# A change to a kernel

A Trainium2 kernel in raw Bass. Each change is traced through the code before it is run; then its result is given, and at the end why.

## The inputs

From the reference program:

~~~python
D_MODEL = 1024
BATCH = 1
SEQ = 1024
DEPTH = 1
DEC_BATCH = 8
DEC_SEQ = 8
PAST_LEN = 2048
PAGE_SIZE = 128
MIX_WIDTH = D_MODEL
DA_WIDTH = MIX_WIDTH // 2
DA_HEAD_DIM = 64
DA_HEADS = DA_WIDTH // (2 * DA_HEAD_DIM)
HG_WIDTH = MIX_WIDTH - DA_WIDTH
HG_EXPAND = 128
HG_HEADS = HG_WIDTH // HG_EXPAND
HG_DV = HG_WIDTH // HG_HEADS
HG_CHUNK = 64
Q_BLOCK = 128
N_GROUPS = 4
EXPERTS_PER_GROUP = 4
N_EXPERTS = N_GROUPS * EXPERTS_PER_GROUP
TOP_K_INNER = 2
EXPERT_FF = D_MODEL // 4
IN_COLS = 3 * DA_WIDTH + 4 * HG_WIDTH
EPS = 1e-6
NEG_INF = -1e30
kernel_name = "hymba_diffattn_hgrn2_hiermoe_step"
~~~

The reference program's inputs, by name, type and shape:

~~~text
x_prompt: float32 [1, 1024, 1024]
x_sample: float32 [8, 8, 1024]
cache_k: float32 [1, 160, 128, 4, 128]
cache_v: float32 [1, 160, 128, 4, 128]
state_hgrn: float32 [1, 8, 4, 128, 128]
page_table: int32 [8, 16]
norm1_w: float32 [1, 1024]
w_in: float32 [1, 1024, 3584]
q_norm_w: float32 [1, 64]
k_norm_w: float32 [1, 64]
lambda_q1: float32 [1, 64]
lambda_k1: float32 [1, 64]
lambda_q2: float32 [1, 64]
lambda_k2: float32 [1, 64]
subln_w: float32 [1, 128]
hg_lb: float32 [2, 512]
hg_norm_w: float32 [1, 128]
w_out: float32 [1, 1024, 1024]
norm2_w: float32 [1, 1024]
w_router_grp: float32 [1, 1024, 4]
b_router_grp: float32 [1, 4]
w_router_exp: float32 [1, 1024, 16]
b_router_exp: float32 [1, 16]
w_gate: float32 [1, 16, 1024, 256]
w_up: float32 [1, 16, 1024, 256]
w_down: float32 [1, 16, 256, 1024]
~~~

## The kernel

This version passes the check below. Parts that the changes do not touch are left out, as marked.

~~~python
from contextlib import ExitStack
import concourse.bass as bass
from concourse import mybir
F32 = mybir.dt.float32
I32 = mybir.dt.int32
U8 = mybir.dt.uint8
ALU = mybir.AluOpType
ACT = mybir.ActivationFunctionType
AX = mybir.AxisListType
D = 1024
KD = D // 128
SEQ = 1024
NT = SEQ // 128
DB, DS = 8, 8
NS = DB * DS
TOK = SEQ + NS
TILES = NT + 1
GROUPS = [(0, 384), (384, 384), (768, 320)]
HEADS = 4
PAGE = 128
PAGES = 16
PG = 4
NPG = PAGES // PG
NE, NG, EG = 16, 4, 4
# ... lines 25 to 37 left out
class Steps:
    def __init__(self, eng, sem):
        self.eng, self.sem, self.n, self.turn, self.per = eng, sem, 0, 0, 0
    def __call__(self, ins):
        ins.then_inc(self.sem, 1)
        self.n += 1
    def wait(self):
        self.eng.wait_ge(self.sem, self.turn * self.per + self.n)
    def begin(self, turn, per):
        self.turn, self.per, self.start = turn, per, self.n
# ... lines 48 to 58 left out
        sb = lambda n, s, dt=F32: ctx.enter_context(nc.sbuf_tensor(n, s, dt))
        m.ident = sb("ident", [128, 128])
# ... lines 61 to 80 left out
        m.ps = ctx.enter_context(nc.psum_tensor("ps", [128, 8, 512], F32))
# ... lines 82 to 99 left out
    sb = lambda n, s, dt=F32: ctx.enter_context(nc.sbuf_tensor(n, s, dt))
    made = []
    def sem(n):
        made.append(ctx.enter_context(nc.semaphore(n)))
        return made[-1]
    sem.made = made
# ... lines 106 to 111 left out
def norm_phase(nc, a, m):
    with ExitStack() as ctx:
        sb, sem = scope(nc, ctx)
# ... lines 115 to 150 left out
        def _(pool):
# ... lines 152 to 156 left out
            step.wait()
# ... lines 158 to 161 left out
            step.wait()
            step(pool.memset(m.halves[0:64, 0:64], 1.0 / 64))
            step.wait()
            step(pool.memset(m.halves[64:128, 64:128], 1.0 / 64))
            step.wait()
        POOL_ALL = 11
        @block.sync
        def _(sp):
# ... lines 170 to 185 left out
        def _(act):
            step = Steps(act, act_step)
            def scale_tile(t, u, n, turn):
                act.wait_ge(x_in[u], turn * 16 + 16)
                step(act.activation(junk[0:n, :], xb[0:n, u, :], ACT.Square, accum_out=ss[0:n, u:u + 1]))
                step.wait()
                step(act.activation(rs[0:n, u:u + 1], ss[0:n, u:u + 1], ACT.Ln, scale=1.0 / D, bias=m.eps[0:n, :]))
                step.wait()
                step(act.activation(rs[0:n, u:u + 1], rs[0:n, u:u + 1], ACT.Exp, scale=-0.5))
                step.wait()
                if not isinstance(t, int) or t >= 2:
                    act.wait_ge(transposed, (t - 1) * 2)
                act.activation(xs[0:n, u, :], xb[0:n, u, :], ACT.Copy, scale=rs[0:n, u:u + 1]).then_inc(xs_ready, 1)
# ... lines 199 to 212 left out
        def _(pe):
# ... lines 214 to 231 left out
        def _(dve):
# ... lines 233 to 240 left out
            step.wait()
# ... lines 242 to 244 left out
            step.wait()
            dve.sem_inc(small, 1)
# ... lines 247 to 260 left out
            step.wait()
            step(dve.tensor_scalar(m.coef[:, 1:2], prod[:, 0, 0:1], LAM_INIT, None, ALU.subtract))
            step(dve.reciprocal(hm[:, :], hs[:, :]))
            step.wait()
            step(dve.tensor_tensor(m.lb[:, :], hb[:, 0, :], hm[:, :], ALU.mult))
            step.wait()
            step(dve.tensor_scalar(m.lb1[:, :], m.lb[:, :], -1.0, 1.0, ALU.mult, ALU.add))
            step.wait()
def attention_phase(nc, a, out, m):
    w_in_d = a.w_in[0, :, :].rearrange("(k p) c -> p k c", p=128)
    with ExitStack() as ctx:
        sb, sem = scope(nc, ctx)
# ... lines 273 to 277 left out
        P = sb("a_P", [128, 2, SEQ])
        A = sb("a_A", [128, SEQ])
        AT = sb("a_AT", [128, SEQ])
# ... lines 281 to 294 left out
        kt_done, kt_ready = sem("a_kt_done"), sem("a_kt_ready")
        stored = sem("a_stored")
        saved = sem("a_saved")
        scored, max_ready, exp_done = sem("a_scored"), sem("a_max_ready"), sem("a_exp_done")
        a_ready, at_done, at_ready, av_done = sem("a_a_ready"), sem("a_at_done"), sem("a_at_ready"), sem("a_av_done")
# ... lines 300 to 306 left out
        def _(sp):
# ... lines 308 to 311 left out
            sp.sem_inc(stored, 1)
            with sp.Fori(0, HEADS) as h:
                for n, w in enumerate((wq, wk, wv)):
                    sp.wait_ge(projected[n] if n < 2 else v8_done, h + 1)
                    sp.dma_start(w[:, :, :], w_in_d[:, :, bass.ds(h * 128 + n * 512, 128)]).then_inc(w_in[n], 16)
# ... lines 317 to 319 left out
                sp.wait_ge(kt_ready, h + 1)
# ... lines 321 to 324 left out
        def _(pool):
            for s in old_sems:
                pool.sem_clear(s)
            pool.sem_inc(saved, 1)
# ... lines 329 to 339 left out
        def _(pe):
# ... lines 341 to 356 left out
            for s in (*projected, v8_done, at_done):
                pe.sem_inc(s, 1)
            with pe.Fori(0, HEADS) as h:
# ... lines 360 to 378 left out
                last.then_inc(kt_done, 1)
                pe.wait_ge(kt_ready, h + 1)
                def score(i):
                    L = (i + 1) * 128
                    for mm in range(2):
                        if i:
                            pe.wait_ge(exp_done, h * 16 + 2 * i - 1 + mm)
                        for c in range(0, L, 512):
                            w0 = min(512, L - c)
                            last = pe.matmul(m.ps[:, 2 * mm + c // 512, 0:w0],
                                             qT[64 * mm:64 * mm + 64, i * 128:i * 128 + 128],
                                             kT[64 * mm:64 * mm + 64, c:c + w0], start=True, stop=True)
                        last.then_inc(scored, 1)
                score(0)
                for i in range(NT):
# ... lines 394 to 396 left out
                    if i:
                        pe.wait_ge(at_ready, h * NT + i)
# ... lines 399 to 401 left out
                    last.then_inc(at_done, 1)
                    pe.wait_ge(at_ready, h * NT + i + 1)
# ... lines 404 to 406 left out
                    last.then_inc(av_done, 1)
# ... lines 408 to 412 left out
        def _(act):
            step = Steps(act, act_step)
            act.sem_inc(o_read, 1)
            load_ln_exp(nc, act)
            with act.Fori(0, HEADS) as h:
                step.begin(h, 2)
                for n, (z, s, banks) in enumerate(((zq, sq, (0, 1, 2)), (zk, sk, (3, 4, 5)))):
                    act.wait_ge(projected[n], h + 1 + 1)
                    for (c0, w0), b in zip(GROUPS, banks):
                        act.activation(z[:, c0:c0 + w0], m.ps[:, b, 0:w0], ACT.Copy)
                        last = act.activation(s[:, c0:c0 + w0], m.ps[:, b, 0:w0], ACT.Square)
                    last.then_inc(squared[n], 1)
                for n, (rr, banks) in enumerate(((rq, (0, 1, 2)), (rk, (3, 4, 5)))):
# ... lines 426 to 431 left out
                def exps(i):
                    L = (i + 1) * 128
                    for mm in range(2):
                        act.wait_ge(max_ready, h * 16 + 2 * i + mm + 1)
                        act.activation(P[:, mm, 0:L], flat[:, 1024 * mm:1024 * mm + L], ACT.Exp,
                                       bias=nmx[:, mm:mm + 1], accum_out=l[:, mm:mm + 1]).then_inc(exp_done, 1)
                exps(0)
                for i in range(NT):
                    act.wait_ge(at_done, h * NT + i + 1 + 1)
                    L = (i + 1) * 128
                    act.activation(AT[:, 0:L], flat[:, 2048:2048 + L], ACT.Copy).then_inc(at_ready, 1)
                    if i + 1 < NT:
                        exps(i + 1)
                act.wait_ge(av_done, h * NT + NT)
                act.wait_ge(head_done, h + 1)
                for g in range(2):
                    step(act.activation(oT[:, g * 512:g * 512 + 512], m.ps[:, 6 + g, :], ACT.Copy))
# ... lines 449 to 458 left out
        def _(dve):
            step = Steps(dve, dve_step)
            dve.sem_inc(head_done, 1)
            with dve.Fori(0, HEADS) as h:
                step.begin(h, 44)
# ... lines 464 to 474 left out
                dve.wait_ge(kt_done, h + 1)
                for g in range(2):
                    step(dve.tensor_copy(kt[:, 4 * g:4 * g + 4, :], m.ps[:, 3 + g, :].rearrange("p (t e) -> p t e", t=4)))
                dve.tensor_copy(kt[0:NS, NT, :], m.ps[0:NS, 5, 0:128]).then_inc(kt_ready, 1)
                def maxes(i):
                    L = (i + 1) * 128
                    for mm in range(2):
                        dve.wait_ge(scored, h * 16 + 2 * i + mm + 1)
                        d = flat[:, 1024 * mm + L - 128:1024 * mm + L]
                        step(dve.tensor_tensor(d, d, m.causal[:, :], ALU.add))
                        step.wait()
# ... lines 486 to 488 left out
                for i in range(NT):
                    L = (i + 1) * 128
                    dve.wait_ge(exp_done, h * 16 + 2 * i + 2)
                    step(dve.reciprocal(r[:, :], l[:, :]))
                    step.wait()
                    step(dve.tensor_tensor(r[:, :], r[:, :], m.coef[:, :], ALU.mult))
                    step.wait()
                    dve.wait_ge(at_done, h * NT + i + 1)
                    step(dve.tensor_scalar(A[:, 0:L], P[:, 0, 0:L], r[:, 0:1], None, ALU.mult))
                    step.wait()
                    dve.scalar_tensor_tensor(A[:, 0:L], P[:, 1, 0:L], r[:, 1:2], A[:, 0:L],
# ... lines 500 to 506 left out
def hgrn_phase(nc, a, out, m):
# ... lines 508 to 512 left out
    with ExitStack() as ctx:
        sb, sem = scope(nc, ctx)
# ... lines 515 to 521 left out
        bmask = sb("h_bmask", [NS, DB])
# ... lines 523 to 525 left out
        E = sb("h_E", [128, 2, TOK])
        X = sb("h_X", [128, 2, TOK])
        AT = sb("h_AT", [128, TILES, 128])
        v = sb("h_v", [128, TILES, 128])
        ket = sb("h_ket", [128, TILES, 128])
        eB = sb("h_eB", [128, NT + DB])
        S = sb("h_S", [128, NT + 1, 128])
        Ss = sb("h_Ss", [128, DB, 128])
        Sn = sb("h_Sn", [128, DB, 128])
        vblk = sb("h_vblk", [NS, DB, 128])
# ... lines 536 to 542 left out
        sub_done, exp_done, x_ready, level_done, level_read = (sem(f"h_{n}") for n in (
            "sub_done", "exp_done", "x_ready", "level_done", "level_read"))
# ... lines 545 to 550 left out
        gate, gate_pool = sem("h_gate"), sem("h_gate_pool")
# ... lines 552 to 563 left out
        def _(sp):
            state = a.state_hgrn[0, :, :, :, :].rearrange("b h k v -> h k b v")
            new = out.hgrn_sample[0, :, :, :, :].rearrange("b h k v -> h k b v")
            sp.sem_inc(stored, 1)
            with sp.Fori(0, HEADS) as h:
                for n in ORDER:
                    sp.wait_ge(v8_done if n == "v" else projected[n], h + 1)
                    sp.dma_start(w[n][:, :, :], w_in_d[:, :, bass.ds(h * 128 + FIRST[n], 128)]).then_inc(w_in[n], 16)
# ... lines 572 to 578 left out
        def _(pool):
# ... lines 580 to 587 left out
            pool.memset(keep[:, SEQ:TOK].rearrange("p (n c) -> p n c", c=DS)[:, :, 0:1], 0.0).then_inc(iota_done, 1)
            with pool.Fori(0, HEADS) as h:
                pool.wait_ge(o_done, h + 1)
                pool.sem_inc(gate_pool, 1)
                pool.memset(AT[:, :, :], 0.0).then_inc(at_zero, 1)
# ... lines 593 to 597 left out
                for lv in range(LEVELS):
                    u = lv % 2
                    pool.wait_ge(exp_done, h * LEVELS + lv + 1)
                    if lv >= 2:
                        pool.wait_ge(level_done, h * NL + lv - 1)
                    ke, _, _ = halves(kk, lv)
                    _, qo, _ = halves(q, lv)
                    ee, eo, _ = halves(E[:, u, :], lv)
                    xe, xo, _ = halves(X[:, u, :], lv)
# ... lines 607 to 609 left out
        def _(pe):
# ... lines 611 to 621 left out
            for s in (*projected.values(), v8_done, o_done):
                pe.sem_inc(s, 1)
            with pe.Fori(0, HEADS) as h:
# ... lines 625 to 640 left out
                for t in range(TILES):
                    last = pe.transpose(flat[0:rows(t), (3072 + t * 128 if t < NT else 2560):(3200 + t * 128 if t < NT else 2688)],
                                        kd[:, cols(t)], m.ident[:, :])
# ... lines 644 to 672 left out
                for t in range(NT):
                    o = flat[:, t * 128:t * 128 + 128]
                    pe.matmul(o, S[:, t, :], qe[:, cols(t)], start=True, stop=False)
                    pe.matmul(o, v[:, t, :], AT[:, t, :], start=False, stop=True)
                for n in range(DB):
                    pe.matmul(m.ps[:, 2, n * DS:n * DS + DS], Ss[:, n, :], qe[:, SEQ + n * DS:SEQ + n * DS + DS],
                              start=(n == 0), stop=False, skip_group_check=True)
                last = pe.matmul(m.ps[:, 2, 0:NS], v[0:NS, NT, :], AT[0:NS, NT, 0:NS], start=False, stop=True,
# ... lines 681 to 687 left out
        def _(act):
            OG = ((0, 0, 512), (1, 512, 512), (2, 1024, NS))
            act.sem_inc(o_read, 1)
            with act.Fori(0, HEADS) as h:
# ... lines 692 to 704 left out
                bs = b[:, SEQ:TOK].rearrange("p (n c) -> p n c", c=DS)[:, :, DS - 1:DS]
                act.activation(eB[:, 0:NT].unsqueeze(2), bp, ACT.Exp)
                act.activation(eB[:, NT:NT + DB].unsqueeze(2), bs, ACT.Exp)
# ... lines 708 to 710 left out
                for lv in range(LEVELS):
                    wd = TOK if lv < SAMPLE_LEVELS else SEQ
                    act.wait_ge(sub_done, h * LEVELS + lv + 1)
                    act.activation(E[:, lv % 2, 0:wd], E[:, lv % 2, 0:wd], ACT.Exp).then_inc(exp_done, 1)
                act.wait_ge(o_done, h + 1 + 1)
                act.wait_ge(head_done, h + 1)
                for bk, s0, n0 in OG:
                    act.activation(oT[:, s0:s0 + n0], m.ps[:, bk, 0:n0], ACT.Copy)
# ... lines 719 to 721 left out
                for bk, (_, s0, n0) in zip((3, 6, 7), OG):
# ... lines 723 to 727 left out
        def _(dve):
# ... lines 729 to 733 left out
            setup.wait()
            setup(dve.tensor_scalar(sh[:, :], si[:, :], 3, None, ALU.logical_shift_right))
            setup.wait()
            setup(dve.tensor_tensor(bmask[:, :], sh[0:NS, 0:DB], ti[0:NS, 0:DB], ALU.is_equal))
            setup.wait()
            for lv in range(LEVELS):
                setup(dve.tensor_scalar(sh[:, :], xi[:, :], lv, None, ALU.logical_shift_right))
                setup.wait()
                setup(dve.scalar_tensor_tensor(mask[:, lv, :], sh[:, :], 1, gt[:, :], ALU.is_equal, ALU.mult))
                setup.wait()
            step = Steps(dve, dve_step)
            dve.sem_inc(head_done, 1)
            dve.sem_inc(mixed, 1)
            with dve.Fori(0, HEADS) as h:
                step.begin(h, 19)
                dve.wait_ge(sig["f"], h + 1)
                step(dve.tensor_scalar(f[:, :], f[:, :], m.lb1[:, bass.ds(h, 1)], m.lb[:, bass.ds(h, 1)], ALU.mult, ALU.add))
                step.wait()
                dve.sem_inc(f_ready, 1)
# ... lines 753 to 756 left out
                for c0, c1, c in ((0, SEQ, 128), (SEQ, TOK, DS)):
# ... lines 758 to 761 left out
                def subs(lv):
# ... lines 763 to 765 left out
                    ee, eo, _ = halves(E[:, lv % 2, :], lv)
                    dve.tensor_tensor(ee, br, be, ALU.subtract)
                    dve.tensor_tensor(eo, bo, br, ALU.subtract).then_inc(sub_done, 1)
                def collect(lv):
                    dve.wait_ge(level_done, h * NL + lv + 1)
                    if lv:
                        dve.wait_ge(level_read, h * NL + lv)
                    dve.sem_inc(gate, 1)
                    u = lv % 2
                    mk = mask[:, lv, :].unsqueeze(1).to_broadcast([128, 4, 128])
                    for g2 in range(2):
                        last = dve.copy_predicated(AT[:, 4 * g2:4 * g2 + 4, :], mk,
                                                   m.ps[:, 2 * u + g2, :].rearrange("p (t n) -> p t n", t=4))
                    if lv in SL:
                        last = dve.copy_predicated(AT[0:NS, NT, 0:NS], mask[0:NS, lv, 0:NS], m.ps[0:NS, 4 + u, 0:NS])
                    last.then_inc(level_read, 1)
# ... lines 782 to 797 left out
                step.wait()
                dve.tensor_tensor(vblk[:, :, :], v[0:NS, NT, :].unsqueeze(1).to_broadcast([NS, DB, 128]),
                                  bmask[:, :].unsqueeze(2).to_broadcast([NS, DB, 128]), ALU.mult).then_inc(v8_ready, 1)
# ... lines 801 to 805 left out
                collect(0)
# ... lines 807 to 810 left out
                for t in range(NT):
                    ins = dve.scalar_tensor_tensor(S[:, t + 1, :], S[:, t, :], eB[:, t:t + 1],
                                                   flat[:, 3072 + t * 128:3200 + t * 128], ALU.mult, ALU.add)
                    step(ins)
                    step.wait()
                dve.sem_inc(s_ready, 1)
                for lv in range(1, NL):
                    collect(lv)
# ... lines 819 to 822 left out
                for n in range(DB):
                    step(dve.scalar_tensor_tensor(Sn[:, n, :], Ss[:, n, :], eB[:, NT + n:NT + n + 1],
                                                  flat[:, 2048 + n * 128:2176 + n * 128], ALU.mult, ALU.add))
                step.wait()
                dve.sem_inc(s_ready, 1)
                dve.wait_ge(ro_ready, h + 1)
                dve.scalar_tensor_tensor(oT[:, :], oT[:, :], m.hgw[:, :], ro[:, :], ALU.mult, ALU.mult).then_inc(head_done, 1)
                dve.wait_ge(head_done, h + 1 + 1)
                dve.tensor_tensor(m.mixT[:, bass.ds(h + HEADS, 1), :].squeeze(1), oT[:, :], g[:, :], ALU.mult).then_inc(mixed, 1)
                step.end(HEADS)
def decode_phase(nc, a, out, m):
    KEYS = PAGES * PAGE
    with ExitStack() as ctx:
        sb, sem = scope(nc, ctx)
        pt = sb("d_pt", [1, DB * PAGES], I32)
        K = sb("d_K", [128, 2, PG, 512])
        V = sb("d_V", [128, 2, PAGES, 512])
        Vn = sb("d_Vn", [DS, 2, 512])
        sN = sb("d_sN", [128, DS])
        KT = sb("d_KT", [128, 2, HEADS, PG * PAGE])
# ... lines 843 to 850 stand in the diff
        C = sb("d_C", [128, 2, 32])
        cmask = sb("d_cmask", [128, DS])
        pr = sb("d_pr", [128, 1], I32)
        tq = sb("d_tq", [128, 1], I32)
        tk = sb("d_tk", [128, DS], I32)
        tqf = sb("d_tqf", [128, 1])
        mx = sb("d_mx", [128, 2])
        nmx = sb("d_nmx", [128, 1])
        l = sb("d_l", [128, 2])
        r = sb("d_r", [128, 1])
        oS = sb("d_oS", [128, HEADS, NS])
        so = sb("d_so", [128, HEADS, NS])
        ro = sb("d_ro", [128, HEADS, NS])
        gate = sem("d_gate")
# ... lines 865 to 877 stand in the diff
        block = ctx.enter_context(nc.Block())
# ... lines 879 to 885 stand in the diff
            with eng.Fori(0, DB // 2 - 1) as i:
                unit(i * 2 + 1, 1, i)
                unit(i * 2 + 2, 0, i)
            unit(DB - 1, 1, DB // 2 - 1)
        @block.sync
        def _(sp):
            sp.dma_start(pt[:, :], a.page_table.rearrange("(o b) n -> o (b n)", o=1)).then_inc(pt_in, 16)
            sp.wait_ge(pt_in, 16)
            def load(b, u, early):
                for g in range(NPG):
                    s = g % 2
                    _, pages = nc.values_load_multi_w_load_instructions(
                        pt[0:1, bass.ds(b * PAGES + g * PG, PG)], engines=[mybir.EngineType.SP], min_val=0,
# ... lines 899 to 905 stand in the diff
                            sp.sem_inc(gate, 1)
                        sp.dma_start(K[:, s, j, :], kc[page, :, :]).then_inc(k_in[s], 16)
                        sp.dma_start(V[:, u, g * PG + j, :], vc[page, :, :]).then_inc(v_in[u], 16)
                sp.dma_start(Vn[:, u, :], out.v_sample[0, b, :, :, :].rearrange("t h e -> t (h e)")).then_inc(v_in[u], 16)
            load(0, 0, True)
            load(1, 1, True)
            with sp.Fori(1, DB // 2) as i:
                for u in range(2):
                    load(i * 2 + u, u, False)
        @block.gpsimd
        def _(pool):
            pool.memset(pat0[:, :], 0.0).then_inc(iota_done, 1)
            pool.memset(pat1[:, :], 0.0).then_inc(iota_done, 1)
            pool.iota(pr[:, :], [[0, 1]], base=0, channel_multiplier=1).then_inc(iota_done, 1)
            pool.iota(tk[:, :], [[1, DS]], base=0, channel_multiplier=0).then_inc(iota_done, 1)
            pool.wait_ge(iota_done, 4)
            for p, base in ((pat0, 0), (pat1, -DS)):
                v = p[:, :].rearrange("p (h t) -> p h t", h=HEADS)
                pool.affine_select(out=v, in_=v, compare_op=ALU.not_equal, fill=1.0, base=base,
# ... lines 925 to 997 stand in the diff
            mean = m.ps[:, 0, 0:HEADS * NS].rearrange("p (h t) -> p h t", h=HEADS)
            act.activation(ro[:, :, :], mean, ACT.Ln, bias=m.eps[:, :]).then_inc(o_read, 1)
            act.wait_ge(o_read, 1)
            act.activation(ro[:, :, :], ro[:, :, :], ACT.Exp, scale=-0.5).then_inc(ro_ready, 1)
        @block.vector
        def _(dve):
            setup = Steps(dve, setup_step)
            dve.wait_ge(iota_done, 6)
            setup(dve.tensor_scalar(tq[:, :], pr[:, :], DS - 1, None, ALU.bitwise_and))
            setup(dve.scalar_tensor_tensor(pat[:, :], pat1[:, :], m.coef[:, 1:2], pat0[:, :], ALU.mult, ALU.add))
            setup.wait()
            setup(dve.tensor_copy(tqf[:, :], tq[:, :]))
            setup.wait()
# ... lines 1011 to 1058 stand in the diff
def mix_phase(nc, a, m):
    NR = NG + NE
    with ExitStack() as ctx:
        sb, sem = scope(nc, ctx)
        wo = sb("m_wo", [128, KD, D])
        wr = sb("m_wr", [128, KD, NR])
        br = sb("m_br", [128, NR])
        xb = sb("m_xb", [128, 2, D])
        hs = sb("m_hs", [128, 2, D])
        ss = sb("m_ss", [128, 2])
        LG = sb("m_LG", [128, TILES, NR])
        place = sb("m_place", [128, TILES, EG])
        gm, gz, tm, v1, v2, w1, w2 = (sb(f"m_{n}", [128, TILES]) for n in ("gm", "gz", "tm", "v1", "v2", "w1", "w2"))
        t4, ohg, oh1, oh2, es, ge = (sb(f"m_{n}", [128, TILES, EG]) for n in ("t4", "ohg", "oh1", "oh2", "es", "ge"))
# ... lines 1073 to 1075 left out
        before = sb("m_before", [128, 128])
# ... lines 1077 to 1094 left out
        shifted, exp_done, v_diff, exp2_done = (sem(f"m_{n}") for n in ("shifted", "exp_done", "v_diff", "exp2_done"))
# ... lines 1096 to 1104 left out
        def _(sp):
# ... lines 1106 to 1131 left out
        def _(pool):
            step = Steps(pool, pool_step)
            def do(ins):
                step(ins)
                step.wait()
            do(pool.memset(LG[:, :, :], 0.0))
            for e in range(EG):
                do(pool.memset(place[:, :, e:e + 1], float(EG - e)))
# ... lines 1140 to 1152 left out
            for p in (m.pos1, m.pos2):
                for t in range(TILES):
                    n = rows(t)
                    pool.indirect_dma_start(m.slot_rows, bass.IndirectOffsetOnAxis(ap=p[0:n, t:t + 1], axis=0),
# ... lines 1157 to 1160 left out
        def _(pe):
            def project(t):
                u, n = t % 2, rows(t)
                for b in range(2):
# ... lines 1165 to 1168 left out
                    for k in range(KD):
                        ins = pe.matmul(m.ps[0:n, 2 * u + b, :], m.mixT[:, k, cols(t)], wo[:, k, b * 512:b * 512 + 512],
                                        start=(k == 0), stop=(k == KD - 1))
                    ins.then_inc(mixed, 1)
            def route(t):
                u, n = t % 2, rows(t)
                pe.wait_ge(hs_ready, t + 1)
                for b in range(2):
                    if t >= 1:
                        pe.wait_ge(evacuated, 2 * (t - 1) + b + 1)
                    for c in range(4):
                        k = 4 * b + c
                        ins = pe.transpose(m.ps[:, 4 + b, c * 128:c * 128 + n], hs[0:n, u, k * 128:k * 128 + 128],
                                           m.ident[0:n, 0:n])
                    ins.then_inc(transposed, 1)
# ... lines 1184 to 1188 left out
                for k in range(KD):
                    ins = pe.matmul(m.ps[0:n, 6 + u, 0:NR], m.xT[:, k, cols(t)], wr[:, k, :],
                                    start=(k == 0), stop=(k == KD - 1))
                ins.then_inc(routed, 1)
# ... lines 1193 to 1197 left out
            def turn_rows():
                pe.wait_ge(rows_in, 16)
                pe.transpose(m.ps[:, 2, 0:SLOTS], rows_t[:, :], m.ident[0:SLOTS, 0:SLOTS]).then_inc(rows_done, 1)
# ... lines 1201 to 1208 left out
        def _(act):
            load_ln_exp(nc, act)
            step = Steps(act, act_step)
            for t in range(TILES):
# ... lines 1213 to 1218 left out
                step.wait()
                step(act.activation(ss[0:n, u:u + 1], ss[0:n, u:u + 1], ACT.Ln, scale=1.0 / D, bias=m.eps[0:n, :]))
                step.wait()
                step(act.activation(ss[0:n, u:u + 1], ss[0:n, u:u + 1], ACT.Exp, scale=-0.5))
                step.wait()
                act.activation(hs[0:n, u, :], m.Y[0:n, t, :], ACT.Copy, scale=ss[0:n, u:u + 1]).then_inc(hs_ready, 1)
            act.wait_ge(shifted, 1)
            act.activation(t4[:, :, :], t4[:, :, :], ACT.Exp).then_inc(exp_done, 1)
# ... lines 1227 to 1229 left out
        def _(dve):
# ... lines 1231 to 1255 left out
            def do(ins):
                step(ins)
                step.wait()
            def first_max(oh, x, mx):
                do(dve.tensor_reduce(mx[:, :], x, AX.X, ALU.max))
                do(dve.tensor_tensor(oh[:, :, :], x, wide(mx), ALU.is_equal))
                do(dve.tensor_tensor(oh[:, :, :], oh[:, :, :], place[:, :, :], ALU.mult))
                do(dve.tensor_reduce(tm[:, :], oh[:, :, :], AX.X, ALU.max))
                do(dve.tensor_tensor(oh[:, :, :], place[:, :, :], wide(tm), ALU.is_equal))
# ... lines 1265 to 1267 left out
            dve.sem_inc(shifted, 1)
            dve.wait_ge(exp_done, 1)
# ... lines 1270 to 1278 left out
            dve.sem_inc(v_diff, 1)
# ... lines 1280 to 1290 left out
            dve.sem_inc(sel_ready, 1)
# ... lines 1292 to 1304 left out
            for n, (s, p) in enumerate(((sel1, m.pos1), (sel2, m.pos2))):
# ... lines 1306 to 1308 left out
            dve.sem_inc(pos_ready, 1)
# ... lines 1310 to 1320 left out
def moe_phase(nc, a, out, m):
    FC = FF // 128
    EW = KD * 2 * FF
    with ExitStack() as ctx:
        sb, sem = scope(nc, ctx)
# ... lines 1326 to 1354 left out
        def _(sp):
# ... lines 1356 to 1359 left out
            def landed(r, turn):
                sp.wait_ge(w_in[r], turn * 48 + 48)
                sp.sem_inc(w_ready, 1)
            def replace(e, r, turn):
                tiles = sp.value_load(m.cum[0:1, bass.ds(e - RING, 1)], min_val=0, max_val=SLOTS)
# ... lines 1365 to 1377 left out
        def _(pool):
            def gather(i, u, turn):
                if turn is not None:
                    pool.wait_ge(x_in[u], turn * 16)
                    pool.wait_ge(x_turned, i - 1)
                pool.tensor_copy(idx[:, u:u + 1], m.slot_tok[:, bass.ds(i, 1)]).then_inc(idx_ready, 1)
                pool.wait_ge(idx_ready, i + 1)
                pool.sem_inc(pool_gate, 1)
                pool.indirect_dma_start(xg[:, u, :], None, m.hn_rows,
                                        bass.IndirectOffsetOnAxis(ap=idx[:, u:u + 1], axis=0)).then_inc(x_in[u], 16)
# ... lines 1388 to 1394 left out
            for t in range(TILES):
# ... lines 1396 to 1398 left out
                for j, p in enumerate((m.pos1, m.pos2)):
                    pool.indirect_dma_start(back[0:n, s, j, :], None, m.expert_rows,
                                            bass.IndirectOffsetOnAxis(ap=p[0:n, t:t + 1], axis=0)).then_inc(back_in[s], 16)
        @block.tensor
        def _(pe):
            def turn_x(i, u, turn):
                pe.wait_ge(x_in[u], turn * 16 + 16)
                if not (isinstance(i, int) and i == 0):
                    pe.wait_ge(xt_ready, i)
                for k in range(KD):
                    ins = pe.transpose(m.ps[:, k // 4, k % 4 * 128:k % 4 * 128 + 128],
                                       xg[:, u, k * 128:k * 128 + 128], m.ident[:, :])
                ins.then_inc(x_turned, 1)
            def expert_of(i):
                e = pe.value_load(m.tile_expert[0:1, bass.ds(i, 1)], min_val=0, max_val=NE - 1)
                r = pe.value_load(m.tile_ring[0:1, bass.ds(i, 1)], min_val=0, max_val=RING - 1)
                return e, r
            def up(i, u):
# ... lines 1417 to 1419 left out
                for k in range(KD):
                    ins = pe.matmul(m.ps[:, 2 + u, :], xgT[:, u, k, :], up_k[:, bass.ds(r * KD + k, 1), :].squeeze(1),
                                    start=(k == 0), stop=(k == KD - 1))
                ins.then_inc(up_done, 1)
            def down(i, u):
                r = pe.value_load(m.tile_ring[0:1, bass.ds(i, 1)], min_val=0, max_val=RING - 1)
                pe.wait_ge(hid_ready, i + 1)
                for f in range(FC):
                    ins = pe.transpose(m.ps[:, 4 + u, f * 128:f * 128 + 128], hid[:, u, f * 128:f * 128 + 128], m.ident[:, :])
                ins.then_inc(h_turned, 1)
                pe.wait_ge(ht_ready, i + 1)
                if not (isinstance(i, int) and i == 0):
                    pe.wait_ge(o_left, i)
                    pe.wait_ge(o_right, i)
                for b in range(2):
                    for f in range(FC):
                        ins = pe.matmul(m.ps[:, 6 + b, :], hT[:, u, f * 128:f * 128 + 128],
                                        down_w[:, bass.ds(r * FC + f, 1), b * 512:b * 512 + 512].squeeze(1),
                                        start=(f == 0), stop=(f == FC - 1))
                    ins.then_inc(tile_done if b else down_done, 1)
            pe.sem_inc(tile_done, 1)
# ... lines 1441 to 1460 left out
        def _(act):
# ... lines 1462 to 1464 left out
            def rest(i, u, turn):
                act.wait_ge(h_turned, i + 1)
                act.activation(hT[:, u, :], m.ps[:, 4 + u, 0:FF], ACT.Copy).then_inc(ht_ready, 1)
                act.wait_ge(down_done, i + 1)
                if not (isinstance(turn, int) and turn == 0):
                    act.wait_ge(o_stored[u], turn * 16)
                act.activation(oE[:, u, 0:512], m.ps[:, 6, :], ACT.Copy).then_inc(o_left, 1)
                act.wait_ge(o_left, i + 1)
                act.wait_ge(o_right, i + 1)
                act.sem_inc(act_gate, 1)
# ... lines 1475 to 1494 left out
        def _(dve):
            def turn(i, u):
                for b in range(2):
# ... lines 1498 to 1501 left out
                    ins = dve.tensor_tensor(xgT[:, u, 4 * b:4 * b + 4, :], p, wn, ALU.mult)
                ins.then_inc(xt_ready, 1)
# ... lines 1504 to 1560 left out
    for name, shape in _OUTS:
# ... lines 1562 to 1565 left out
~~~

## The check

Each version is built for the chip and then run in the instruction-level simulator with its race detector on. The run must end, and the outputs must be finite and agree with the reference within bounds. A version can fail by a data race, a semaphore race, a deadlock, NaN or inf, wrong values, a read of memory that it has not written, or a refusal by the build. The simulator fills memory that was never written with NaN and refuses most reads of bytes that still belong to an earlier tile.

## Change 1, to the kernel above

~~~diff
--- before.py
+++ after.py
@@ -843,8 +843,9 @@
         qb = sb("d_qb", [128, 2, HEADS, 32])
         kb = sb("d_kb", [128, 2, HEADS, DS])
         P = sb("d_P", [128, 2, KEYS + DS])
-        AT = sb("d_AT", [128, PAGES * 32])
-        ATn = sb("d_ATn", [DS, 32])
+        PT = sb("d_PT", [128, 2, PG * 128])
+        PTn = sb("d_PTn", [DS, 128])
+        O = sb("d_O", [128, 512])
         pat0 = sb("d_pat0", [128, 32])
         pat1 = sb("d_pat1", [128, 32])
         pat = sb("d_pat", [128, 32])
@@ -865,13 +866,12 @@
         pt_in = sem("d_pt_in")
         k_in = [sem("d_k_in0"), sem("d_k_in1")]
         v_in = [sem("d_v_in0"), sem("d_v_in1")]
-        k_used = sem("d_k_used")
         kt_done = sem("d_kt_done")
         kt_ready = [sem("d_kt_ready_even"), sem("d_kt_ready_odd")]
         qb_ready, scored, max_ready, exp_done, c_ready = (sem(f"d_{n}") for n in (
             "qb_ready", "scored", "max_ready", "exp_done", "c_ready"))
-        at_done, at_ready, at_done_lag, av_done, o_ready = (sem(f"d_{n}") for n in (
-            "at_done", "at_ready", "at_done_lag", "av_done", "o_ready"))
+        pt_done, pt_ready, new_done, new_read = (sem(f"d_{n}") for n in ("pt_done", "pt_ready", "new_done", "new_read"))
+        av_done, acc_ready, picked, o_ready = (sem(f"d_{n}") for n in ("av_done", "acc_ready", "picked", "o_ready"))
         o_squared, o_meaned, o_read, ro_ready = (sem(f"d_{n}") for n in ("o_squared", "o_meaned", "o_read", "ro_ready"))
         iota_done, setup_step, dve_step, act_step = (sem(f"d_{n}") for n in (
             "iota_done", "setup_step", "dve_step", "act_step"))
@@ -879,7 +879,7 @@
         flat = m.ps[:, :, :].rearrange("p b n -> p (b n)")
         kc = a.cache_k[0, :, :, :, :].rearrange("n p h e -> n p (h e)")
         vc = a.cache_v[0, :, :, :, :].rearrange("n p h e -> n p (h e)")
-        S_NEW, AT_NEW, OT = m.ps[:, 6, 0:DS], m.ps[0:DS, 4, 0:32], m.ps[:, 5, 0:32]
+        S_NEW, PT_NEW, OT = m.ps[:, 4, 0:DS], m.ps[0:DS, 4, 128:256], m.ps[:, 7, 0:HEADS * DS]
         VROUND = (PAGES + 1) * 16
         def requests(eng, unit):
             unit(0, 0, None)
@@ -899,7 +899,7 @@
                         max_val=a.cache_k.shape[1] - 1)
                     for j, page in enumerate(pages):
                         if j == 0 and (not early or b * NPG + g >= 2):
-                            sp.wait_ge(k_used, b * NPG + g - 1)
+                            sp.wait_ge(kt_done, (b * NPG + g - 1) * HEADS)
                             sp.sem_inc(gate, 1)
                         if j == 0 and g == 0 and not early:
                             sp.wait_ge(av_done, b - 1)
@@ -925,73 +925,122 @@
                                    pattern=[[-32, HEADS], [-1, DS]], channel_multiplier=1).then_inc(iota_done, 1)
         @block.tensor
         def _(pe):
-            def scores(b, u, first):
-                for g in range(NPG):
+            def transpose_keys(b, g, h, first):
+                if h == 0:
                     pe.wait_ge(k_in[g % 2], (b * 2 + g // 2 + 1) * PG * 16)
+                if not (first and g == 0 and h < 2):
+                    pe.wait_ge(kt_ready[h % 2], b * 8 + g * 2 + h // 2)
+                if not first and g == 0 and h == 0:
+                    pe.wait_ge(new_read, b)
+                for j in range(PG):
+                    ins = pe.transpose(m.ps[:, 4 + h % 2, j * 128:j * 128 + 128],
+                                       K[:, g % 2, j, h * 128:h * 128 + 128], m.ident[:, :])
+                ins.then_inc(kt_done, 1)
+            def score(b, u, g, h):
+                pe.wait_ge(kt_ready[h % 2], b * 8 + g * 2 + h // 2 + 1)
+                return pe.matmul(m.ps[32 * h:32 * h + 32, g, :], qb[:, u, h, :], KT[:, g % 2, h, :],
+                                 start=True, stop=True)
+            def transpose_map(b, u, g):
+                if g:
+                    pe.wait_ge(pt_ready, b * NPG + g)
+                else:
+                    pe.wait_ge(exp_done, b + 1)
+                    pe.wait_ge(o_ready, b + 1)
+                for j in range(PG):
+                    p = (g * PG + j) * 128
+                    ins = pe.transpose(m.ps[:, 7, j * 128:j * 128 + 128], P[:, u, p:p + 128], m.ident[:, :])
+                ins.then_inc(pt_done, 1)
+            def values(b, u, g):
+                pe.wait_ge(pt_ready, b * NPG + g + 1)
+                for j in range(PG):
+                    pe.matmul(m.ps[:, 6, :], PT[:, g % 2, j * 128:j * 128 + 128], V[:, u, g * PG + j, :],
+                              start=(g == 0 and j == 0), stop=False)
+            def new_values(b, u):
+                pe.wait_ge(new_read, b + 2)
+                pe.matmul(m.ps[:, 6, :], PTn[:, :], Vn[:, u, :], start=False, stop=True).then_inc(av_done, 1)
+            def pick(b, u):
+                pe.wait_ge(acc_ready, b + 1)
+                pe.wait_ge(c_ready, b + 1)
+                for h in range(HEADS):
+                    ins = pe.matmul(m.ps[:, 7, h * DS:h * DS + DS], O[:, h * 128:h * 128 + 128],
+                                    C[:, u, h * DS:h * DS + DS], start=True, stop=True)
+                ins.then_inc(picked, 1)
+            def unit(b, u, i):
+                last = isinstance(b, int) and b == DB - 1
+                pe.wait_ge(qb_ready, b + 1)
+                if i is not None:
+                    pe.wait_ge(exp_done, b)
+                for g in range(1, NPG):
                     for h in range(HEADS):
-                        if not (first and g == 0 and h < 2):
-                            pe.wait_ge(kt_ready[h % 2], b * 8 + g * 2 + h // 2)
-                        if g == 0 and h == 1 and not first:
-                            pe.wait_ge(o_ready, b)
-                        for j in range(PG):
-                            ins = pe.transpose(m.ps[:, 4 + h % 2, j * 128:j * 128 + 128],
-                                               K[:, g % 2, j, h * 128:h * 128 + 128], m.ident[:, :])
-                        ins.then_inc(kt_done, 1)
-                    if g == 0:
-                        pe.wait_ge(qb_ready, b + 1)
-                        if not first:
-                            pe.wait_ge(exp_done, b)
-                    for p in range(2):
-                        pe.wait_ge(kt_ready[p], b * 8 + g * 2 + 2)
-                    for h in range(HEADS):
-                        ins = pe.matmul(m.ps[32 * h:32 * h + 32, g, :], qb[:, u, h, :], KT[:, g % 2, h, :],
-                                        start=True, stop=True)
-                    ins.then_inc(k_used, 1)
+                        transpose_keys(b, g, h, i is None)
+                        score(b, u, g - 1, h)
+                    if i is not None:
+                        if g == 1:
+                            pe.wait_ge(v_in[1 - u], i * VROUND + VROUND)
+                        else:
+                            values(b - 1, 1 - u, g - 2)
+                        transpose_map(b - 1, 1 - u, g - 1)
                 for h in range(HEADS):
-                    ins = pe.matmul(m.ps[32 * h:32 * h + 32, 6, 0:DS], qb[:, u, h, :],
+                    score(b, u, NPG - 1, h)
+                for h in range(HEADS):
+                    ins = pe.matmul(m.ps[32 * h:32 * h + 32, 4, 0:DS], qb[:, u, h, :],
                                     kb[:, u, h, :], start=True, stop=True)
                 ins.then_inc(scored, 1)
-            def values(b, u, i):
-                pe.wait_ge(c_ready, b + 1)
-                pe.wait_ge(at_ready, b + 1)
-                for j in range(PAGES):
-                    pe.matmul(m.ps[:, 7, j * 32:j * 32 + 32], P[:, u, j * 128:j * 128 + 128], C[:, u, :],
-                              start=True, stop=True)
-                pe.matmul(AT_NEW, P[:, u, KEYS:KEYS + DS], C[:, u, :], start=True, stop=True).then_inc(at_done, 1)
-                pe.wait_ge(v_in[u], i * VROUND + VROUND)
-                pe.wait_ge(at_ready, b + 2)
-                for h in range(HEADS):
-                    o = m.ps[:, 5, h * DS:h * DS + DS]
-                    for j in range(PAGES):
-                        pe.matmul(o, V[:, u, j, h * 128:h * 128 + 128],
-                                  AT[:, j * 32 + h * DS:j * 32 + h * DS + DS], start=(j == 0), stop=False)
-                    ins = pe.matmul(o, Vn[:, u, h * 128:h * 128 + 128], ATn[:, h * DS:h * DS + DS],
-                                    start=False, stop=True)
-                ins.then_inc(av_done, 1)
-            def unit(b, u, i):
-                scores(b, u, i is None)
                 if i is not None:
-                    values(b - 1, 1 - u, i)
+                    pe.transpose(PT_NEW, P[:, 1 - u, KEYS:KEYS + DS], m.ident[:, :]).then_inc(new_done, 1)
+                    values(b - 1, 1 - u, 2)
+                    transpose_map(b - 1, 1 - u, 3)
+                if not last:
+                    for h in range(2):
+                        transpose_keys(b + 1, 0, h, False)
+                if i is not None:
+                    values(b - 1, 1 - u, 3)
+                    new_values(b - 1, 1 - u)
+                if not last:
+                    for h in range(2, HEADS):
+                        transpose_keys(b + 1, 0, h, False)
+                if i is not None:
+                    pick(b - 1, 1 - u)
+            for h in range(HEADS):
+                transpose_keys(0, 0, h, True)
             requests(pe, unit)
-            values(DB - 1, 1, DB // 2 - 1)
+            pe.wait_ge(v_in[1], DB // 2 * VROUND)
+            pe.wait_ge(new_read, DB)
+            pe.wait_ge(exp_done, DB)
+            pe.transpose(PT_NEW, P[:, 1, KEYS:KEYS + DS], m.ident[:, :]).then_inc(new_done, 1)
+            for g in range(NPG):
+                transpose_map(DB - 1, 1, g)
+                values(DB - 1, 1, g)
+            new_values(DB - 1, 1)
+            pick(DB - 1, 1)
             pe.wait_ge(o_squared, 1)
             pe.matmul(m.ps[:, 0, 0:HEADS * NS], m.ones[:, :], so[:, :, :].rearrange("p h t -> p (h t)"),
                       start=True, stop=True).then_inc(o_meaned, 1)
         @block.scalar
         def _(act):
             load_ln_exp(nc, act)
+            def keys(b, g):
+                for h in (1, 3):
+                    act.wait_ge(kt_done, b * 16 + g * 4 + h + 1)
+                    act.activation(KT[:, g % 2, h, :], m.ps[:, 5, :], ACT.Copy).then_inc(kt_ready[1], 1)
+            def map_out(b, g):
+                act.wait_ge(pt_done, b * NPG + g + 1)
+                act.activation(PT[:, g % 2, :], m.ps[:, 7, :], ACT.Copy).then_inc(pt_ready, 1)
             def unit(b, u, i):
-                for g in range(NPG):
-                    for h in (1, 3):
-                        act.wait_ge(kt_done, b * 16 + g * 4 + h + 1)
-                        act.activation(KT[:, g % 2, h, :], m.ps[:, 5, :], ACT.Copy).then_inc(kt_ready[1], 1)
+                for g in range(1, NPG):
+                    keys(b, g)
+                    if i is not None and g >= 2:
+                        map_out(b - 1, g - 1)
                 act.wait_ge(max_ready, b + 1)
-                if i is not None:
-                    act.wait_ge(at_done_lag, b)
                 act.activation(P[:, u, 0:KEYS], flat[:, 0:KEYS], ACT.Exp, bias=nmx[:, :], accum_out=l[:, 0:1])
                 act.activation(P[:, u, KEYS:KEYS + DS], sN[:, :], ACT.Exp, bias=nmx[:, :],
                                accum_out=l[:, 1:2]).then_inc(exp_done, 1)
+                if not (isinstance(b, int) and b == DB - 1):
+                    keys(b + 1, 0)
+            keys(0, 0)
             requests(act, unit)
+            for g in (1, 2):
+                map_out(DB - 1, g)
             act.wait_ge(o_ready, DB + 1)
             act.activation(so[:, :, :], oS[:, :, :], ACT.Square).then_inc(o_squared, 1)
             act.wait_ge(o_meaned, 1)
@@ -1011,48 +1060,71 @@
             setup(dve.tensor_scalar(cmask[:, :], tk[:, :], tqf[:, :], NEG, ALU.is_gt, ALU.mult))
             setup.wait()
             dve.sem_inc(o_ready, 1)
-            dve.sem_inc(at_ready, 1)
-            dve.sem_inc(at_done_lag, 1)
             step = Steps(dve, dve_step)
-            def unit(b, u, i):
-                if not isinstance(b, int) or b >= 2:
-                    dve.wait_ge(scored, b - 1)
+            def keys(b, g):
+                for h in (0, 2):
+                    dve.wait_ge(kt_done, b * 16 + g * 4 + h + 1)
+                    dve.tensor_copy(KT[:, g % 2, h, :], m.ps[:, 4, :]).then_inc(kt_ready[0], 1)
+            def queries(b, u):
                 dve.tensor_copy(kb[:, u, :, :], m.kS[:, :, bass.ds(b * DS, DS)])
                 dve.tensor_copy(qb[:, u, :, :], m.qbd[:, :, bass.ds(b, 1), :].squeeze(2)).then_inc(qb_ready, 1)
-                for g in range(NPG):
-                    for h in (0, 2):
-                        dve.wait_ge(kt_done, b * 16 + g * 4 + h + 1)
-                        dve.tensor_copy(KT[:, g % 2, h, :], m.ps[:, 4, :]).then_inc(kt_ready[0], 1)
+            def map_out(b, g):
+                dve.wait_ge(pt_done, b * NPG + g + 1)
+                dve.tensor_copy(PT[:, g % 2, :], m.ps[:, 7, :]).then_inc(pt_ready, 1)
+            def new_map(b):
+                dve.wait_ge(new_done, b + 1)
+                dve.tensor_copy(PTn[:, :], PT_NEW).then_inc(new_read, 1)
+            def collect(b):
+                dve.wait_ge(av_done, b + 1)
+                dve.tensor_copy(O[:, :], m.ps[:, 6, :]).then_inc(acc_ready, 1)
+            def unit(b, u, i):
+                last = isinstance(b, int) and b == DB - 1
+                for g in range(1, NPG):
+                    keys(b, g)
+                    if i is not None and g == 1:
+                        map_out(b - 1, 0)
                 dve.wait_ge(scored, b + 1)
                 step(dve.tensor_tensor(sN[:, :], S_NEW, cmask[:, :], ALU.add))
+                if i is not None:
+                    new_map(b - 1)
+                step.wait()
+                if i is None:
+                    dve.sem_inc(new_read, 1)
                 step(dve.tensor_reduce(mx[:, 0:1], flat[:, 0:KEYS], AX.X, ALU.max))
-                step.wait()
                 step(dve.tensor_reduce(mx[:, 1:2], sN[:, :], AX.X, ALU.max))
                 step.wait()
                 dve.tensor_reduce(nmx[:, :], mx[:, :], AX.X, ALU.max, negate=True).then_inc(max_ready, 1)
                 if i is not None:
-                    collect(b - 1)
+                    map_out(b - 1, 3)
+                if not last:
+                    queries(b + 1, 1 - u)
+                    keys(b + 1, 0)
                 dve.wait_ge(exp_done, b + 1)
                 step(dve.tensor_tensor(r[:, :], l[:, 0:1], l[:, 1:2], ALU.add))
                 step.wait()
                 step(dve.reciprocal(r[:, :], r[:, :]))
                 step.wait()
                 dve.tensor_scalar(C[:, u, :], pat[:, :], r[:, :], None, ALU.mult).then_inc(c_ready, 1)
-            def collect(b):
-                dve.wait_ge(at_done, b + 1)
-                step(dve.tensor_copy(AT[:, :], m.ps[:, 7, :]))
-                dve.tensor_copy(ATn[:, :], AT_NEW).then_inc(at_ready, 1)
-                dve.sem_inc(at_done_lag, 1)
-                dve.wait_ge(av_done, b + 1)
+                if i is not None:
+                    collect(b - 1)
+                    place(b - 1)
+            def place(b):
+                dve.wait_ge(picked, b + 1)
                 dve.tensor_copy(oS[:, :, bass.ds(b * DS, DS)], OT.rearrange("p (h t) -> p h t", h=HEADS)).then_inc(o_ready, 1)
+            queries(0, 0)
+            keys(0, 0)
             unit(0, 0, None)
             with dve.Fori(0, DB // 2 - 1) as i:
-                step.begin(i, 12)
+                step.begin(i, 10)
                 unit(i * 2 + 1, 1, i)
                 unit(i * 2 + 2, 0, i)
                 step.end(DB // 2 - 1)
             unit(DB - 1, 1, DB // 2 - 1)
+            new_map(DB - 1)
+            map_out(DB - 1, 0)
+            map_out(DB - 1, 3)
             collect(DB - 1)
+            place(DB - 1)
             dve.wait_ge(ro_ready, 1)
             dve.scalar_tensor_tensor(m.mixT[:, 0:HEADS, SEQ:TOK], oS[:, :, :], m.subw[:, :], ro[:, :, :],
                                      ALU.mult, ALU.mult)
~~~

### Trace

1. The diff in order:
 - Buffers: `AT`, `ATn` go; `PT` [128,2,512], `PTn` [8,128] and `O` [128,512] arrive.
 - Semaphores: `k_used`, `at_done`, `at_ready`, `at_done_lag` go; `pt_done`, `pt_ready`, `new_done`, `new_read`, `acc_ready`, `picked` arrive.
 - PSUM views: `S_NEW` moves to bank 4 columns 0:8, `PT_NEW` is bank 4 partitions 0:8 columns 128:256, `OT` is bank 7 columns 0:32.
 - SP: the K slot wait becomes `kt_done >= (b*NPG+g-1)*HEADS`.
 - PE: key transposes, scores, map transposes, values, new values and pick are interleaved; group 0 of the next batch is transposed inside the current unit.
 - ACT: `keys`, and `map_out` for groups 1 and 2.
 - DVE: `keys`, `queries`, `map_out` for 0 and 3, `new_map`, `collect`, `place`; 10 steps per loop turn.

2. Shapes. `PT` holds four 128-column blocks per slot, and `values` takes `PT[:, g % 2, j*128:j*128+128]` with K=128, M=128 against V of 512 columns, filling bank 6. `PTn` is K=8, M=128 against `Vn[:, u, :]`, K=8, N=512. `pick` takes 128 columns of `O` and 8 columns of `C`, giving 8 columns per head. Bank outputs are at most 512 fp32. Each new buffer is written first: `PT` by `map_out`, `PTn` by `new_map`, `O` by `collect`. These close.

3. Are the DVE step counts right? One unit steps sN, mx0, mx1, r add and reciprocal: 5. Two units give 10, matching `step.begin(i, 10)`.

4. Can `KT` be overwritten while `score` reads it? The copy for (g,h) waits on the `kt_done` of its transpose, which follows `score(g-2,h)` on PE. The Trainium skill's TensorE page says MATMULs start and complete in program order, so the slot is free. For g=0 of the next batch, `score(b,u,2,h)` ran in the g=3 trip. This closes.

5. Map path, b-1=0 in unit 1. At g=1, `transpose_map(0,0,0)` waits `exp_done >= 1` and `o_ready >= 1`; setup gives `o_ready` 1. DVE's `map_out(0,0)` makes `pt_ready` 1. At g=2, `values(0,0,0)` waits for 1, then `transpose_map(0,0,1)` waits `pt_ready >= 1`; ACT makes it 2. At g=3, `values` waits for 2, the next transpose follows, and ACT makes it 3. Increments from the two engines alternate through `pt_done`, so no wait can be met by the wrong one.

6. Bank 4 in unit 1. The new scores are written after `score(1,1,3,2)` waits `kt_ready[0] >= 8+6+1+1 = 16`, so the last key copy has left. After `ins.then_inc(scored, 1)` PE goes straight to `pe.transpose(PT_NEW, ...)`. DVE, released by `scored >= 2`, reads `S_NEW` across all partitions of bank 4. Does any wait stand between that read and the PE write? None does: `new_read` is waited on only later, in `transpose_keys` and `new_values`. The bytes are disjoint, but the bank and quadrant 0 are shared, which the Trainium skill's PSUM page names as a collision for two engines. Whether they overlap depends on timing and on how the detector treats disjoint columns.

7. `new_read` counts. Unit 0's `sem_inc` gives 1; `new_map(0)` in unit 1 gives 2. `transpose_keys(1,0,0,False)` waits for 1, `transpose_keys(2,0,0,False)` waits for 2, and `new_values(0)` waits for 2. All are supplied by DVE before it needs later PE work.

8. SP loads against the new PE order. K counts: each batch adds two groups of 4 pages per slot, 128 per slot. `load(0,0,True)` and `load(1,1,True)` give `k_in[0]` = 256 in total. Their waits need `kt_done` up to (7-1)*4 = 24, supplied by key transposes through unit 1's second group. V of batches 0 and 1 needs no `av_done`.

9. `load(2,0,False)`: at g=0, j=0 SP waits `kt_done >= (8-1)*4 = 28`. Batch 0 gives 16 and unit 1's g=1 to g=3, with the four of group 0 done in unit 0, bring it to 32, so this passes. Then the kept lines `if j == 0 and g == 0 and not early:` / `sp.wait_ge(av_done, b - 1)` demand `av_done >= 1`. Both waits precede `sp.dma_start(K[:, s, j, :], ...)`, so no K page of batch 2 has been requested yet.

10. Who supplies `av_done` 1? Only `new_values(0, 0)`, in unit 1. Unit 1 on PE, after `scored`, runs: PT_NEW, `values(0,0,2)`, `transpose_map(0,0,3)`, then `for h in range(2): transpose_keys(b + 1, 0, h, False)`, and only then `values(0,0,3)` and `new_values(0,0)`.

11. What does `transpose_keys(2, 0, 0, False)` need? With h=0 it waits `k_in[0] >= (2*2+0+1)*4*16 = 320`. Step 8 gives 256. The missing 64 are the four K pages of batch 2, group 0, which SP issues only after `av_done >= 1`.

12. Could another instruction break the cycle? `k_in` comes only from these K loads, `av_done` only from `new_values`, and PE takes its queue in order, so `new_values(0,0)` cannot overtake the blocked wait. In the old order, `scores(2)` ran in unit 2, after `values(0)` in unit 1 had raised `av_done`; moving the group 0 transposes ahead of `new_values` closed the loop. The lines between the SP waits and the DMA cannot undo a wait already printed.

13. Remaining places. P slots: exp(b) waits `max_ready`, which follows `scored` and all PE reads of batch b-2. Bank 6 is restarted only after `pick` has waited `acc_ready`. Bank 7: `pick` follows `pt_ready` for group 3, and the next map waits `o_ready`. PE's last unit skips b+1, as do ACT and DVE.

14. Weighing. The bank 4 overlap of step 6 is possible and timing-dependent. The cycle of steps 9 to 11 holds on every schedule: SP waits for `av_done` 1 while PE waits for `k_in[0]` 320. The forecast is that the decode phase stops in its second unit with instructions waiting on each other, with a bank conflict report as the lesser alternative.

Verdict before the run: it deadlocks (chance of passing: 3 in 100).

### Result

The version failed with a data race.

~~~text
PsumBankConflict: PSUM bank conflict (core 0): DVE READ(ps) and the earlier PE WRITE(ps) both use PSUM bank 4, partitions 0-31, and nothing orders them: the earlier instruction is PE instruction #2229 and engine DVE is only synchronized with PE instructions through #2228.
Prior Instruction I-3629 :  PE Matmult out=[dt.float32@ps_set+2176:[[4096, 8], [1, 128]]] in=[dt.float32@ident_set:[[128, 128], [1, 128]], dt.float32@d_P_set+2048:[[4112, 128], [1, 8]]] start_tensor_calc=True stop_tensor_calc=True is_transpose=True tile_size=(128, 32) tile_position=(0, 0)  update:S[d_new_done]++1
Current Instruction I-4377 : DVE TensorTensor wait:S[d_scored]>=R[DVE_tmp_4374] out=[dt.float32@d_sN_set:[[8, 128], [1, 8]]] in=[dt.float32@ps_set+2048:[[4096, 128], [1, 8]], dt.float32@d_cmask_set:[[8, 128], [1, 8]]] op=AluOpType.add  update:S[d_dve_step]++1
~~~

## Trying a fix

Step 6 found it: PE #2229 is the `PT_NEW` transpose, and `d_scored` orders DVE's `S_NEW` read only through #2228. Bank 5, already drained, separates them under the existing `new_read` wait. The cycle of steps 9 to 12 also needs K issued before the `av_done` wait.

~~~diff
--- before.py
+++ after.py
@@ -880,5 +880,5 @@
         kc = a.cache_k[0, :, :, :, :].rearrange("n p h e -> n p (h e)")
         vc = a.cache_v[0, :, :, :, :].rearrange("n p h e -> n p (h e)")
-        S_NEW, PT_NEW, OT = m.ps[:, 4, 0:DS], m.ps[0:DS, 4, 128:256], m.ps[:, 7, 0:HEADS * DS]
+        S_NEW, PT_NEW, OT = m.ps[:, 4, 0:DS], m.ps[0:DS, 5, 128:256], m.ps[:, 7, 0:HEADS * DS]
         VROUND = (PAGES + 1) * 16
         def requests(eng, unit):
@@ -902,8 +902,9 @@
                             sp.wait_ge(kt_done, (b * NPG + g - 1) * HEADS)
                             sp.sem_inc(gate, 1)
-                        if j == 0 and g == 0 and not early:
-                            sp.wait_ge(av_done, b - 1)
-                            sp.sem_inc(gate, 1)
                         sp.dma_start(K[:, s, j, :], kc[page, :, :]).then_inc(k_in[s], 16)
+                    if g == 0 and not early:
+                        sp.wait_ge(av_done, b - 1)
+                        sp.sem_inc(gate, 1)
+                    for j, page in enumerate(pages):
                         sp.dma_start(V[:, u, g * PG + j, :], vc[page, :, :]).then_inc(v_in[u], 16)
                 sp.dma_start(Vn[:, u, :], out.v_sample[0, b, :, :, :].rearrange("t h e -> t (h e)")).then_inc(v_in[u], 16)
~~~

`score(b, u, 3, 3)` waits for ACT's last bank 5 copy, and the next key transposes wait for `new_read`, so `PT_NEW` fits there. All four K pages of batch 2 reach `k_in[0]` 320 before SP waits for `av_done`; PE can then reach `new_values`. V stays guarded and the totals are unchanged. Remaining risks are page values held across two loops and an unseen race later in the interleaving; both look smaller than the chance of passing. Chance of passing: 85 in 100.

The patched version passed the check.

The run confirms that the conflict is gone and that no other fault shows; the patched version was not run on a chip. The patch cures the fault: the `PT_NEW` transpose may still overlap the `S_NEW` read, now in different banks. The K and V hunk was not tested alone, so the cycle it removes rests on the trace's count. The four K pages of batch 2, group 0 are only issued before SP waits for `av_done`. They may land, and bring `k_in[0]` to 320, while SP is already waiting, and that is enough to break the cycle. Group 1's K pages of a looped batch still queue behind the `av_done` wait.

## Why change 1 failed

The deciding rule is the Trainium skill's PSUM page: guard by bank and quadrant, not by address. Before the change `S_NEW` stood in bank 6 and `AT_NEW` in bank 4, so the two never shared a bank. A chip could be harmed: the same page measured collisions at disjoint columns when the accesses overlap in time.

The trace in hindsight. Step 6 found the exact pair, then left it as depending "on timing and on how the detector treats disjoint columns". The page it cited already says that disjoint columns collide, and the check asks for an order, which step 6 had shown to be absent. Step 14 then ranked it as "the lesser alternative". PE program order in unit 1 settles the ranking: the `PT_NEW` transpose comes before `transpose_keys(b + 1, 0, h, False)`, and the DVE read waits only for `scored`, so the conflict is reached before the blocked wait. Step 5 is also wrong that the increments of the two engines alternate: DVE makes the first of a batch, ACT the next two and DVE the last. Its conclusion holds, since each increment follows its own `pt_done` count and each map transpose after the first waits for the increment before it.

The cycle of steps 9 to 12 recounts correctly: 256 of the 320 on `k_in[0]`, with SP held at `av_done` 1. It never showed in a run, since the conflict stopped the failing version first. The patched version does not have it: batch 2's group 0 K pages wait only for `kt_done` 28, which batch 1's key transposes supply.

To carry over. When a change moves two PSUM views into one bank, check that any two accesses by different engines to the same 32-partition quadrant of that bank are ordered, reads and writes alike and disjoint columns included. Rank an unordered pair by where it stands in program order before any later deadlock.
